# A change to a kernel

A Trainium2 kernel in raw Bass. Each change is traced through the code before it is run; then its result is given, and at the end why.

## The inputs

From the reference program:

~~~python
D_MODEL = 1024
BATCH = 1
SEQ = 1024
DEPTH = 2
ML_HEADS = 4
ML_DK = 64
ML_DV = 128
ML_CHUNK = 64
CONV_K = 4
GLA_HEADS = 4
GLA_DK = 64
GLA_DV = 128
GLA_CHUNK = 64
GLA_LOWRANK = 16
GLA_TAU = 16.0
ML_QK_W = ML_HEADS * ML_DK
ML_V_W = ML_HEADS * ML_DV
GLA_QK_W = GLA_HEADS * GLA_DK
GLA_V_W = GLA_HEADS * GLA_DV
AB_SPLITS = (2 * ML_QK_W, ML_V_W, ML_V_W, ML_HEADS, ML_HEADS, GLA_QK_W, GLA_QK_W, GLA_V_W, GLA_V_W, GLA_LOWRANK)
AB_IN = sum(AB_SPLITS)
AB_OUT = ML_V_W + GLA_V_W
SWA_Q_HEADS = 16
SWA_KV_HEADS = 2
SWA_HEAD_DIM = 64
SWA_GROUP = SWA_Q_HEADS // SWA_KV_HEADS
WINDOW = 128
ROT_DIM = SWA_HEAD_DIM // 4
ROPE_THETA = 500000.0
QKV_W = (SWA_Q_HEADS + 2 * SWA_KV_HEADS) * SWA_HEAD_DIM
N_GROUPS = 4
EXPERTS_PER_GROUP = 8
N_EXPERTS = N_GROUPS * EXPERTS_PER_GROUP
TOP_K = 2
D_FF_EXPERT = 512
MOE_BLOCK = 128
EPS = 1e-6
kernel_name = "hybrid_mlstm_gla_swa_hmoe"
F32 = jnp.float32
~~~

The reference program's inputs, by name, type and shape:

~~~text
x: float32 [1, 1024, 1024]
positions: int32 [1, 1024]
mix_norm: float32 [2, 1024]
ffn_norm: float32 [2, 1024]
final_norm: float32 [1024]
ab_w_in: float32 [1, 1024, 3096]
ab_conv_w: float32 [1, 4, 512]
ab_conv_b: float32 [1, 512]
ml_igate_b: float32 [1, 4]
ml_fgate_b: float32 [1, 4]
ml_head_norm: float32 [1, 512]
gla_w_lr_up: float32 [1, 16, 256]
gla_gate_b: float32 [1, 256]
gla_head_norm: float32 [1, 512]
ab_w_out: float32 [1, 1024, 1024]
swa_w_qkv: float32 [1, 1024, 1280]
swa_b_qkv: float32 [1, 1280]
swa_sinks: float32 [1, 16]
swa_w_o: float32 [1, 1024, 1024]
swa_b_o: float32 [1, 1024]
router_group_w: float32 [2, 1024, 4]
router_group_b: float32 [2, 4]
router_expert_w: float32 [2, 1024, 32]
router_expert_b: float32 [2, 32]
expert_w_gate: float32 [2, 32, 1024, 512]
expert_w_up: float32 [2, 32, 1024, 512]
expert_w_down: float32 [2, 32, 512, 1024]
~~~

## The kernel

This version passes the check below. Parts that the changes do not touch are left out, as marked.

~~~python
from contextlib import ExitStack
import concourse.bass as bass
from concourse import mybir
F32 = mybir.dt.float32
F32R = mybir.dt.float32r
I32 = mybir.dt.int32
U32 = mybir.dt.uint32
ALU = mybir.AluOpType
ACT = mybir.ActivationFunctionType
AX = mybir.AxisListType
ds = bass.ds
P = 128
BANK = 512
EPS = 1e-6
NEG = -1e30
# ... lines 16 to 20 left out
Q_HEADS, KV_HEADS, HEAD_DIM, WINDOW = 16, 2, 64, 128
# ... lines 22 to 25 left out
def bc(ap, axis, n):
    a = ap.unsqueeze(axis)
    shape = list(a.shape)
    shape[axis] = n
    return a.broadcast_to(shape)
# ... lines 31 to 59 left out
        self.hot, self.top = mem.sb("hot", [P, 2, 2, N_EXPERTS]), mem.sb("top", [P, 8, 8])
# ... lines 61 to 66 left out
        self.block_hot, self.work = exact[:, 256:768].rearrange("p (k l n) -> p k l n", k=2, l=LEVELS), x[:, 256:320].rearrange("p (k n) -> p k n", k=2)
        self.both, self.before = (exact[:, at:at + 128].rearrange("p (t e) -> p t e", t=4) for at in (768, 896))
        self.made, self.masked = y[:, 0:256], y[:, 256:288]
        self.group_top, self.full = y[:, 288:296], y[:, 318:326]
        self.group_at, self.chosen_at = y[:, 296:304].bitcast(U32), y[:, 304:312].bitcast(U32)
        self.place, self.slot, self.level = (y[:, at:at + 2].bitcast(I32) for at in (312, 314, 316))
# ... lines 73 to 93 left out
        last = v.tensor_scalar(R.before[:, 0], R.hot[:, 0, 0], 0.0, None, ALU.mult)
    else:
        last = v.tensor_tensor(R.before[:, t % 4], R.before[:, (t - 1) % 4].bitcast(F32), R.both[:, (t - 1) % 4].bitcast(F32), ALU.add)
# ... lines 97 to 113 left out
        last = v.scalar_tensor_tensor(R.block_hot[:, k], bc(c["iota"][:, 0:LEVELS], 2, N_EXPERTS), R.level[:, k:k + 1], bc(R.valued[:, k], 1, LEVELS), ALU.is_equal, ALU.mult)
# ... lines 115 to 122 left out
        last = mm(entered, R.slot_hot[:, k], R.block_hot[:, k].rearrange("p l n -> p (l n)"), start=(k == 0), stop=(k == 1))
# ... lines 124 to 155 left out
def experts(nc, keeper, c, A, layer, R, logits, weight, u_rows, y_rows, raw, raw_ready, over, after, ahead):
# ... lines 157 to 161 left out
    with ExitStack() as ctx:
# ... lines 163 to 173 left out
        (last_hi, last_lo), hot = split_tensor(mem, "last", [P, 1024]), mem.sb("hot", [P, 8, P], F32R)
# ... lines 175 to 177 left out
        g_top, g_sum, g_shift, top = mem.sb("g_top", [P, 8]), mem.sb("g_sum", [P, 8]), mem.sb("g_shift", [P, 8, 4]), mem.sb("top", [P, 2, 8])
# ... lines 179 to 262 left out
                    last = nc.tensor.transpose(x_turned[:, k], x_rows[j][:, k * P:(k + 1) * P], c["ident"][:])
# ... lines 264 to 292 left out
                    last = nc.tensor.transpose(hid_turned[:, k], hid[:, k * P:(k + 1) * P], c["ident"][:])
# ... lines 294 to 303 left out
                nc.tensor.transpose(x_turned[:, k % 4], c["ident"][:], c["ident"][:])
# ... lines 305 to 307 left out
                    last = nc.tensor.transpose(x_turned[:, k], x_rows[0][:, k * P:(k + 1) * P], c["ident"][:])
# ... lines 309 to 331 left out
                nc.tensor.transpose(x_turned[:, k % 4], c["ident"][:], c["ident"][:])
            down_of(E - 1, (last_pair, 6))
        def scalar(act):
            def make_hi(unit):
                act.wait_ge(raw_ready[raw_slot(unit)], loaded_count(unit))
                act.wait_ge(unit_done, number(unit) + 1)
                nc.scalar.activation(split[split_slot(unit)][0][:], raw[raw_slot(unit)][:], ACT.Copy).then_inc(hi_ready, 1)
            def x_high(e):
                act.wait_ge(x_turned_s, e + 1)
                nc.scalar.activation(x_hi[:], x_turned[:], ACT.Copy).then_inc(x_hi_s, 1)
# ... lines 342 to 345 left out
            def hid_high(e):
                act.wait_ge(hid_turned_s, e + 2)
                nc.scalar.activation(hid_hi[:], hid_turned[:], ACT.Copy).then_inc(hid_hi_s, 1)
            def copy_y(e, j, down_unit):
                act.wait_ge(unit_done, done_count(down_unit))
                act.wait_ge(y_free, e + 1)
                nc.scalar.activation(y[j][:], y_out[:], ACT.Copy).then_inc(y_copied, 1)
# ... lines 353 to 355 left out
            nc.scalar.activation(top[:, 1], top[:, 1], ACT.Exp).then_inc(powered, 1)
            for half, (turned, done) in enumerate(((first_turned, first_hi), (x_turned_s, x_hi_s))):
                act.wait_ge(turned, 1)
                nc.scalar.activation(x_hi[:, 4 * half:4 * half + 4], x_turned[:, 4 * half:4 * half + 4], ACT.Copy).then_inc(done, 1)
# ... lines 360 to 389 left out
            for cols in row_halves:
                nc.scalar.activation(last_hi[:, cols], y_out[:, cols], ACT.Copy, scale=w_slot[:] if weighted else 1.0).then_inc(last_hi_made, 1)
# ... lines 392 to 394 left out
        def vector(dve):
# ... lines 396 to 418 left out
            v.tensor_tensor(g_shift[:], logits[:, :, 0:4], bc(g_top[:], 2, 4), ALU.subtract).then_inc(shifted, 1)
# ... lines 420 to 445 left out
                v.tensor_tensor(last_parts[:].rearrange("p (t n) -> p t n", t=8), bc(c["ident"][:], 1, 8), bc(w_last[:], 2, P), ALU.mult)\
# ... lines 447 to 490 left out
        def multiply_last(t, outs, first, halves=(0, 1)):
# ... lines 492 to 511 left out
def experts_over(nc, keeper, c, A, layer, R, u_rows, y_rows):
# ... lines 513 to 516 left out
    with ExitStack() as ctx:
        mem = Memory(nc, ctx, f"over{layer}", keeper)
        mem.sb("first", [P, 3 * 2048])
        x_rows, x_cols = mem.sb("x_rows", [P, 1024]), mem.sb("x_cols", [P, 8, P])
        silu, hid, y = mem.sb("silu", [P, BANK]), mem.sb("hid", [P, BANK]), mem.sb("y", [P, 1024])
        up, hid_cols = mem.sb("up", [P, 8, BANK]), mem.sb("hid_cols", [P, 4, P])
        mem.sb("pad", [P, 7 * BANK])
        gate, down = mem.sb("gate", [P, 8, BANK]), mem.sb("down", [P, 4, 1024])
# ... lines 525 to 529 left out
        def each_block(engine, body, first=None, last=None):
# ... lines 531 to 567 left out
        def tensor(pe):
            pe.sem_inc(s["y_made"], 1)
            def body(b, e):
                pe.wait_ge(s["gathered"], 16 * b + 16)
                for k in range(8):
                    last = nc.tensor.transpose(x_turned[:, k], x_rows[:, k * P:(k + 1) * P], c["ident"][:])
# ... lines 574 to 576 left out
                for w, out in ((gate, gate_out), (up, up_out)):
# ... lines 578 to 581 left out
                for k in range(4):
                    last = nc.tensor.transpose(hid_turned[:, k], hid[:, k * P:(k + 1) * P], c["ident"][:])
                last.then_inc(s["hid_turned_"], 1)
                pe.wait_ge(s["hid_cols_"], b + 1)
                for half in range(2):
                    for k in range(4):
                        last = nc.tensor.matmul(y_out[:, half * BANK:(half + 1) * BANK], hid_cols[:, k],
                                                down[:, k, half * BANK:(half + 1) * BANK], start=(k == 0), stop=(k == 3))
                last.then_inc(s["y_made"], 1)
            each_block(pe, body)
        def scalar(act):
            def body(b, e):
# ... lines 594 to 597 left out
                nc.scalar.activation(y[:], y_out[:], ACT.Copy).then_inc(s["y_copied"], 1)
# ... lines 599 to 647 left out
            second.vector(dve)
def make_constants(nc, mem, A):
    c = {}
# ... lines 651 to 657 stand in the diff
        ("gate_bias", [P, 8], F32), ("sinks", [P, Q_HEADS], F32),
        ("lr_up", [LR_LOW + LOWRANK + 1, GLA_HEADS * DK], F32), ("router_b", [P, 2, ROUTED], F32),
    ):
# ... lines 661 to 666 left out
    for name, src, n in params:
        row_loads.append((slice(at, at + n), src.rearrange("(k p) -> k p", p=P)))
# ... lines 669 to 672 left out
    loads = [
# ... lines 674 to 676 left out
        (c["lr_up"][0:LOWRANK, :], A["gla_w_lr_up"][0]),
        (c["lr_up"][LR_LOW:LR_LOW + LOWRANK, :], A["gla_w_lr_up"][0]),
        (c["lr_up"][LR_LOW + LOWRANK:LR_LOW + LOWRANK + 1, :], A["gla_gate_b"]),
    ]
    for layer in range(2):
        loads.append((c["router_b"][:, layer, 0:4], broadcast_row(A["router_group_b"][layer], P)))
        loads.append((c["router_b"][:, layer, GROUP_COLS:ROUTED], broadcast_row(A["router_expert_b"][layer], P)))
# ... lines 684 to 690 stand in the diff
    nc.gpsimd.iota(c["token2"][:], pattern=[[2 * P, 8]], base=0, channel_multiplier=2, allow_small_or_imprecise_dtypes=True)
    pool.drain()
    down, up = ([[-1, P]], 1), ([[1, P]], -1)
    for name, (pattern, step), op, fill in (
        ("ident", down, ALU.not_equal, 1.0), ("tri", up, ALU.is_ge, 0.0),
        ("tri_gla", up, ALU.is_ge, 0.0), ("causal_add", down, ALU.is_ge, NEG),
    ):
        nc.gpsimd.affine_select(out=c[name][:], in_=c[name][:], pattern=pattern, compare_op=op, fill=fill,
# ... lines 699 to 707 stand in the diff
    nc.gpsimd.memset(c["tri_gla"][0:GLA_CHUNK, GLA_CHUNK:P], 0.0)
    for group in range(N_GROUPS):
        nc.gpsimd.memset(c["group"][:, PER_GROUP * group:PER_GROUP * (group + 1)], float(group))
# ... lines 711 to 714 left out
def layer0(nc, c, A, h, row_loads, const_loads, logits, router, gate_rows, u_rows, R, raw_ring, ring_ready, ahead):
    T, SLOTS, RAW, UNITS = 8, 3, 3, 9
    with ExitStack() as ctx:
# ... lines 718 to 748 left out
        prob, prob_t = mem.sb("prob", [P, BANK]), mem.sb("prob_t", [P, BANK])
# ... lines 750 to 766 left out
        fabs, lexp, logf, bcum, r, top, m_prev, big_m, carried, m_last = (part_of(64 + 32 * j, 4) for j in range(10))
        neg_m, floor, s_inter, k_weight, decay = (small(x) for x in ("neg_m", "floor", "s_inter", "k_weight", "decay"))
        mean, shift, den, den_intra, inv = (small(x) for x in ("mean", "shift", "den", "den_intra", "inv"))
# ... lines 770 to 772 left out
        root, scale, square = mem.sb("root", [P, T]), mem.sb("scale", [P, T]), c["causal_add"]
        pairs = [mem.ps(f"pair{j}", [P, 1024]) for j in range(4)]
        bank = lambda n: pairs[n // 2][:, (n % 2) * BANK:(n % 2 + 1) * BANK]
        x_turned = [chunks(pairs[2 + j][:]) for j in range(2)]
        EVEN, ODD, C_, AB = (bank(n) for n in (4, 5, 6, 7))
        by_row_half = pairs[2][:].rearrange("p (o w a n) -> p o w a n", o=2, w=2, a=2)
        ml_scores, gla_scores, gla_out = by_row_half[:, :, 0], by_row_half[:, :, 1], by_row_half[:, :, 0]
        chunk_states = [x[:, 256:512] for x in (EVEN, ODD)]
        P_, Q_ = bank(2), bank(3)
# ... lines 782 to 811 left out
        GATES, VALUES, N, GROUPS = 16, 32, 48, 24
        value = lambda t, mixer, a, b: h[:, t, mixer * BANK + a:mixer * BANK + b]
        span = lambda t: slice(P * t, P * (t + 1))
        place = lambda i: (i + 5) % UNITS
        taken_after = lambda n: n if n <= GATES else n - (VALUES - GATES)
        with nc.Block() as block:
            @block.sync
            def _(sp):
# ... lines 820 to 869 left out
                for t in range(T):
# ... lines 871 to 879 left out
                    if t + 3 == T:
                        sp.wait_ge(s["gla_made"], T)
                        sp.wait_ge(s["prob_made"], T)
# ... lines 883 to 887 left out
            def _(pool):
# ... lines 889 to 932 left out
                g.tensor_tensor(router[:], router[:], bc(c["ffn_gain0"], 2, ROUTED), ALU.mult).then_inc(s["router_scaled"], 1)
# ... lines 934 to 941 left out
            def _(pe):
# ... lines 943 to 946 left out
                        nc.tensor.transpose(bank(3)[:, (k % 4) * P:(k % 4 + 1) * P], c["ident"][:], c["ident"][:])
# ... lines 948 to 953 left out
                        last = nc.tensor.transpose(x_turned[t % 2][:, k], rows[t % 2][:, k * P:(k + 1) * P], c["ident"][:])
# ... lines 955 to 1000 left out
                        last = nc.tensor.transpose(if_turned[:, t], small_cols[rows_, span(t)], c["ident"][rows_, rows_])
# ... lines 1002 to 1018 left out
                        last = nc.tensor.transpose(bank(6 + t % 2)[:, span(head)], bc(r[:, t, head], 1, P), c["ident"][:])
# ... lines 1020 to 1029 left out
                def carry(t):
                    pe.wait_ge(s["m_made"], t + 1)
                    pe.wait_ge(s["spread_taken"], T)
                    mm(bank(6)[:, 0:4], c["last_row"][:], carried[:, t], start=True, stop=True).then_inc(s["m_carried"], 1)
                def last_m():
                    pe.wait_ge(s["big_m_made"], 1)
                    mm(bank(7)[:, 0:32], c["last_row"][:], big_m[:].rearrange("p t h -> p (t h)"), start=True, stop=True).then_inc(s["last_made"], 1)
                def scores(t):
# ... lines 1038 to 1051 left out
                    last.then_inc(s["scored"], 1)
                def turn_keys(t):
# ... lines 1054 to 1056 left out
                    else:
                        pe.wait_ge(s["prob_copied"], t)
                    for a in range(2):
                        nc.tensor.transpose(C_[:, a * P:(a + 1) * P], qk[:, 2 + a, span(t)], c["ident"][:])
                    for a in range(2):
                        last = nc.tensor.transpose(C_[:, 256 + a * P:256 + (a + 1) * P], k_end[t % 2][:, a], c["ident"][:])
                    last.then_inc(s["k_turned"], 1)
                def turn_prob(t):
                    pe.wait_ge(s["prob_made"], t + 1)
                    pe.wait_ge(s["k_end_copied"], t + 1)
                    for j in range(4):
                        last = nc.tensor.transpose(C_[:, j * P:(j + 1) * P], prob[:, j * P:(j + 1) * P], c["ident"][:])
                    last.then_inc(s["prob_turned"], 1)
# ... lines 1070 to 1099 left out
                def ml_intra(t):
                    pe.wait_ge(s["prob_copied"], t + 1)
# ... lines 1102 to 1123 left out
                def turn_out(u, half):
# ... lines 1125 to 1127 left out
                    if u == MIXED:
                        if half == 0:
                            pe.wait_ge(s["prob_copied"], T)
# ... lines 1131 to 1141 left out
                        last = nc.tensor.transpose(out_bank(u, half)[:, (k % 4) * P:(k % 4 + 1) * P], h[:, u, k * P:(k + 1) * P], c["ident"][:])
# ... lines 1143 to 1175 left out
                        last = nc.tensor.transpose(row_bank(u, half)[:, (k % 4) * P:(k % 4 + 1) * P], h[:, u, k * P:(k + 1) * P], c["ident"][:])
# ... lines 1177 to 1253 left out
                        nc.tensor.transpose(ODD[:, (k % 4) * P:(k % 4 + 1) * P], c["ident"][:], c["ident"][:])
# ... lines 1255 to 1293 left out
                nc.tensor.transpose(bank(0)[:, 0:60], channel_rows, c["ident"][0:60, 0:60]).then_inc(s["by_channel_turned"], 1)
# ... lines 1295 to 1334 left out
            def _(act):
# ... lines 1336 to 1339 left out
                def x_root(t):
# ... lines 1341 to 1343 left out
                    a.activation(root[:, t:t + 1], c["sums"][:, t:t + 1], ACT.Sqrt, bias=c["eps"][:], scale=1.0 / 1024).then_inc(s["rooted"], 1)
                def u_high(t):
                    act.wait_ge(s["turned_u"], t + 1)
                    a.activation(u_hi[:, t], x_turned[t % 2], ACT.Copy).then_inc(s["u_hi_made"], 1)
                def unit_high(i):
# ... lines 1349 to 1356 left out
                    a.activation(unit_hi[:, place(i)], raw[i % RAW][:], ACT.Copy, scale=c["mix_gain0"][:, i % 8:i % 8 + 1]).then_inc(s["unit_hi_made"], 1)
                def copy_small(half):
# ... lines 1359 to 1362 left out
                    for rows_ in (slice(0, LR_LOW + LOWRANK), slice(IF_HIGH, IF_LOW + 8)):
                        a.activation(small_cols[rows_, half * BANK:(half + 1) * BANK], x[rows_], ACT.Copy).then_inc(s["small_copied"], 1)
# ... lines 1365 to 1370 left out
                def decays(i):
# ... lines 1372 to 1376 left out
                    a.activation(g_exp[:, pair, 8 * half:8 * half + 8], bank(4 + i % 2).rearrange("p (c t) -> p c t", t=GLA_CHUNK)[:, :, GLA_CHUNK - 1],
                                 ACT.Exp).then_inc(s["sums_taken"], 1)
# ... lines 1379 to 1415 left out
                a.activation(lexp[:], lexp[:], ACT.Ln, bias=1.0).then_inc(s["gates_log"], 1)
                a.activation(z_log, z_log, ACT.Ln, bias=1.0).then_inc(s["z_logged"], 1)
# ... lines 1418 to 1452 left out
                def copy_k_end(t):
# ... lines 1454 to 1456 left out
                    a.activation(k_end_rows[:], C_[:, 256:512], ACT.Copy).then_inc(s["k_end_copied"], 1)
                def copy_prob(t):
                    act.wait_ge(s["prob_turned"], t + 1)
                    if t >= 1:
                        act.wait_ge(s["ml_made"], t)
                    a.activation(prob_t[:], C_, ACT.Copy).then_inc(s["prob_copied"], 1)
                def w_high(k):
                    act.wait_ge(w_ready[k], 16)
                    a.activation(w_hi[:, k], w_raw[:, k], ACT.Copy, scale=c["y_gain"][:, k:k + 1]).then_inc(s["w_hi_made"], 1)
# ... lines 1466 to 1472 left out
                def copy_gla(t):
                    act.wait_ge(s["gla_made"], t + 1)
                    a.activation(value(t, 1, 0, BANK).rearrange("p (a o d) -> p o a d", a=2, o=2), gla_out, ACT.Copy).then_inc(s["gla_copied"], 1)
                    act.drain()
                def squares(t):
# ... lines 1478 to 1481 left out
                    for head in range(4):
                        a.activation(square[:], value(t, 0, head * DV, (head + 1) * DV), ACT.Square, bias=shift[:, t, head:head + 1],
                                     accum_out=spread[:, t, head:head + 1])
                        act.drain()
                    a.activation(rstd[:, t], spread[:, t], ACT.Sqrt, bias=c["eps"][:], scale=1.0 / DV).then_inc(s["spread_done"], 1)
# ... lines 1487 to 1496 left out
                def out_high(u, half):
# ... lines 1498 to 1500 left out
                    a.activation(o_hi[:, 4 * half:4 * half + 4], chunks(out_bank(u, half)), ACT.Copy).then_inc(s["o_hi_made"], 1)
                def h_root(u):
# ... lines 1503 to 1505 left out
                    a.activation(root[:, u:u + 1], c["sums"][:, u:u + 1], ACT.Sqrt, bias=c["eps"][:], scale=1.0 / 1024).then_inc(s["h_rooted"], 1)
                def router_cols(u, half):
# ... lines 1508 to 1510 left out
                    a.activation(r_cols[:, 4 * half:4 * half + 4], chunks(row_bank(u, half)), ACT.Copy).then_inc(s["r_cols_made"], 1)
                def scale_last_rows():
# ... lines 1513 to 1515 left out
                    a.activation(rows_b, rows_b, ACT.Copy, scale=scale[:, T - 1:T]).then_inc(s["last_rows_scaled"], 1)
# ... lines 1517 to 1562 left out
                for u in range(2):
                    act.wait_ge(ring_ready[u], 16)
                    a.activation(ahead.w_hi[u][:], raw_ring[u][:], ACT.Copy).then_inc(ahead.hi_ready, 1)
            @block.vector
            def _(dve):
# ... lines 1568 to 1605 left out
                def mask_r(t):
                    dve.wait_ge(s["spread_made"], t + 1)
                    v.tensor_tensor(shifted[:, t], heads(bank(6 + t % 2)), bc(c["causal_add"][:], 1, 4), ALU.add).then_inc(s["spread_taken"], 1)
# ... lines 1609 to 1733 left out
                def weighted_keys(t):
# ... lines 1735 to 1737 left out
                    by_head = lambda x: x.rearrange("p (h d) -> p h d", h=4)
                    v.scalar_tensor_tensor(by_head(k_rows[:]), by_head(C_[:, 0:256]), DK ** -0.5, bc(k_weight[:, t], 2, DK), ALU.mult, ALU.mult)\
                        .then_inc(s["k_rows_made"], 1)
                def probabilities(t):
                    dve.wait_ge(s["scored"], t + 1)
                    dve.wait_ge(s["shift_made"], t + 1)
                    if t >= 1:
                        dve.wait_ge(s["prob_turned"], t)
# ... lines 1746 to 1748 left out
                    last.then_inc(s["prob_made"], 1)
# ... lines 1750 to 1769 left out
                def combine_ml(t):
# ... lines 1771 to 1787 left out
                    v.reciprocal(inv[:, t], den[:, t]).then_inc(s["comb_made"], 1)
# ... lines 1789 to 1839 left out
                    last = v.scalar_tensor_tensor(logits[:, u], logits_at(u), scale[:, u:u + 1], c["router_b"][:, 0], ALU.mult, ALU.add)
# ... lines 1841 to 1942 left out
def layer1(nc, keeper, before, c, A, h, weight, y_rows, logits, router, u_rows, R, raw_ring, ring_ready, S, ahead):
    n_q, n_kv, half = Q_HEADS * HEAD_DIM, KV_HEADS * HEAD_DIM, ROT // 2
    n_qk, n_heads = n_q + n_kv, Q_HEADS + KV_HEADS
    GROUPS, PER, T = 4, 4, 8
    LAST = GROUPS * T
    OUT = PER * HEAD_DIM
    W_O_HIGH_AT = {1: (0, 1), 2: (2, 3), 3: (4, 5), 4: (6, 7)}
    W_O_LOW_AT = {1: (0,), 2: (1, 2), 3: (3, 4), 4: (5, 6), 5: (7,)}
    with ExitStack() as ctx:
# ... lines 1952 to 1954 left out
            first.sb("before", [P, 5 * 2048])
            o_hi, o_lo = split_tensor(first, "o", [P, 8, P])
        with ExitStack() as under:
            first = Memory(nc, under, "l1v", keeper)
            first.sb("before", [P, 4 * 2048])
            kv_first = first.sb("kv_first", [P, 1024], F32R)
            first.sb("bias", [P, 1024])
# ... lines 1962 to 1980 left out
        with ExitStack() as under:
            first = Memory(nc, under, "l1s", keeper)
            split_work = [first.sb(f"work{j}", [P, 1024], F32R) for j in range(7)]
        work = [mem.sb(f"work{j}", [P, 1024]) for j in range(7)]
        work, split_work = [[x[n] for n in (3, 4, 0, 5, 6, 1, 2)] for x in (work, split_work)]
# ... lines 1986 to 1990 left out
        root, scale, neg_sinks = mem.sb("root", [P, T]), mem.sb("scale", [P, T]), mem.sb("neg_sinks", [P, Q_HEADS])
        top, neg_top, total, sink_part = ([mem.sb(f"{x}{j}", [P, PER]) for j in range(3)] for x in ("top", "neg_top", "total", "sink_part"))
        newton = mem.sb("newton", [P, 1])
        inv = [mem.sb(f"inv{j}", [P, PER]) for j in range(3)]
# ... lines 1995 to 2005 stand in the diff
        wide = [mem.ps(f"wide{j}", [P, 3 * BANK]) for j in range(2)]
        proj = [w[:, 0:2 * BANK] for w in wide]
        k_turn = [w[:, n_qk + n_kv:n_qk + n_kv + P] for w in wide]
        scores, out, product, Q_ = wide[0][:, 0:2 * BANK], wide[0][:, 2 * BANK:], wide[1][:, 0:2 * BANK], wide[1][:, 2 * BANK:]
        four = lambda x: x.rearrange("p (k n) -> p k n", k=4)
        row_bank = lambda u, half: Q_ if u < T - 2 else scores[:, half * BANK:(half + 1) * BANK]
        logits_at = lambda u: Q_[:, 0:ROUTED] if u < T - 2 else turned[:, 4 * (u - T + 2), 0:ROUTED]
        ranks_at = lambda t: Q_[:, 64:64 + N_EXPERTS] if t < T - 2 else out[:, 64:64 + N_EXPERTS] if t < T - 1 else turned[:, 0, 64:64 + N_EXPERTS]
        entered_at = lambda t: (out if t in (T - 3, T - 1) else Q_)[:, 128:128 + TABLE]
        counted = product[:, 0:N_EXPERTS]
# ... lines 2016 to 2022 stand in the diff
        w_ready, y_ready, stored = ([mem.sem(f"{n}{j}") for j in range(k)] for n, k in (("w_ready", 4), ("y_ready", 4), ("stored", 3)))
        w_in, w_o = A["swa_w_qkv"][0].rearrange("(k p) n -> p k n", p=P), A["swa_w_o"][0].rearrange("(k p) n -> p k n", p=P)
# ... lines 2025 to 2031 left out
        y.insert(1, [work[0][:], work[2][:]])
        y_slot = lambda t: 0 if t == 0 else 1 + (t - 1) % 3
        squares = lambda t: bias_o if t == 0 else y[y_slot(t)][0] if t < 4 else work[0][:]
        def w_high(act, u):
            act.wait_ge(w_ready[u], 16)
            before.until_last_unit(act, 4 + u // 2)
            for k in (2 * u, 2 * u + 1):
                last = nc.scalar.activation(w_hi[:, k], w_in_raw[u][:, k % 2], ACT.Copy, scale=c["mix_gain1"][:, k:k + 1])
# ... lines 2040 to 2059 left out
        def vector_early(dve):
# ... lines 2061 to 2076 left out
            v.tensor_scalar(neg_sinks[:], c["sinks"][:], -1.0, None, ALU.mult)
# ... lines 2078 to 2136 left out
        def gpsimd(pool):
# ... lines 2138 to 2171 left out
            g.tensor_tensor(router[:], router[:], bc(c["ffn_gain1"], 2, ROUTED), ALU.mult).then_inc(s["router_scaled"], 1)
# ... lines 2173 to 2195 left out
        def tensor(pe):
# ... lines 2197 to 2200 left out
                        last = nc.tensor.transpose(turned[:, k], h[:, 0, k * P:(k + 1) * P], c["ident"][:])
                    last.then_inc(s[signal], 1)
            def turn_u(t):
                pe.wait_ge(s["combined"], t + 1)
                pe.wait_ge(s["lo_made"], t)
                for k in range(8):
                    last = nc.tensor.transpose(turned[:, k], h[:, t, k * P:(k + 1) * P], c["ident"][:])
                last.then_inc(s["u_turned"], 1)
            def split_product(out_cols, hi, lo, w_done, part=range(8)):
                for k in part:
                    if w_done is not None:
                        pe.wait_ge(s["w_split"], w_done + k // 2)
                    for b in range(2):
                        cols = slice(b * BANK, (b + 1) * BANK)
# ... lines 2215 to 2256 left out
            def turn_first_queries():
                pe.wait_ge(s["lo_made"], T)
                for k in range(8):
                    last = nc.tensor.transpose(turned[:, k], q[:, 0, k * P:(k + 1) * P], c["ident"][:])
                last.then_inc(s["q_turned"], 1)
            def turn_k(t, dst):
# ... lines 2263 to 2265 left out
                nc.tensor.transpose(dst, q[:, t, n_q:n_qk], c["ident"][:]).then_inc(s["k_turned"], 1)
            def score(G):
                n, g = G // GROUPS, G % GROUPS
                if G == 0:
                    pe.wait_ge(s["taken"], 2 * (T - 1))
                else:
                    pe.wait_ge(s["masked_made"], G)
                if n == 0:
                    pe.wait_ge(s["q_copied"], 1)
                else:
                    pe.wait_ge(s["q_next"], G - GROUPS + 1)
                pe.wait_ge(s["keys_made"], n + 1)
                blocks = range(0 if n else 1, 2)
                for i in range(2):
                    for odd in range(2):
                        part = slice(HEAD_DIM * odd, HEAD_DIM * (odd + 1))
                        at = (2 * odd + i) * 2 * P
                        last = nc.tensor.matmul(scores[:, at + blocks[0] * P:at + 2 * P], q_cols[n % 2][part, 2 * g + i], keys[part, g // 2, n + blocks[0]:n + 2],
# ... lines 2284 to 2303 stand in the diff
                    pe.wait_ge(s["keys_made"], T - 1)
                else:
                    pe.wait_ge(s["o_lo_made"], G)
                    if G <= LAST - GROUPS:
# ... lines 2308 to 2316 stand in the diff
                if n < T - 1:
                    pe.wait_ge(s["rotated"], n + 2)
                    for i in range(2):
                        last = nc.tensor.transpose(out[:, OUT + i * P:OUT + (i + 1) * P], q[:, n + 1, (2 * g + i) * P:(2 * g + i + 1) * P],
                                                   c["ident"][:])
                last.then_inc(s["out_ready"], 1)
            def project_out(u, b, first, end):
                hi, lo = o_halves[u % 2]
                cols = slice(b * BANK, (b + 1) * BANK)
                for k in range(first, end):
                    if k % 2 == 0 and b == 0:
                        pe.wait_ge(s["o_lo_made"], GROUPS * u + k // 2 + 1)
# ... lines 2329 to 2338 left out
            def turn_rows(u, half):
# ... lines 2340 to 2347 left out
                elif u == T - 2:
                    pe.wait_ge(s["masked_made"], LAST)
# ... lines 2350 to 2352 left out
                for k in range(4 * half, 4 * half + 4):
                    last = nc.tensor.transpose(dst[:, (k % 4) * P:(k % 4 + 1) * P], h[:, u, k * P:(k + 1) * P], c["ident"][:])
                last.then_inc(s["r_turned"], 1)
            def route_product(u, part=range(8)):
# ... lines 2357 to 2363 stand in the diff
                    last = nc.tensor.matmul(logits_at(u), r_cols[:, k], router[:, k], start=(k == 0), stop=(k == 7))
                if k == 7:
                    last.then_inc(s["r_made"], 1)
# ... lines 2367 to 2369 left out
            def enter(t):
                pe.wait_ge(s["marked"], t + 1)
                if t == T - 3:
                    pe.wait_ge(s["o_lo_made"], LAST)
                    pe.wait_ge(s["q_next"], LAST - GROUPS)
                enter_tokens(nc.tensor.matmul, R, entered_at(t)).then_inc(s["entered"], 1)
            def count():
                nc.tensor.matmul(counted, c["ones_exact"][:], R.both[:, (T - 1) % 4], start=True, stop=False)
                nc.tensor.matmul(counted, c["ones_exact"][:], R.before[:, (T - 1) % 4], start=False, stop=True).then_inc(s["counted"], 1)
# ... lines 2379 to 2385 stand in the diff
                if w >= 0 and (g, late) == (0, 0):
                    turn_rows(w, 0)
                if w >= 0 and (g, late) == (2, 0):
# ... lines 2389 to 2393 left out
                if u >= 0:
                    first, end = (units if u else first_units)[g, late]
# ... lines 2396 to 2429 left out
            def early_turns(n):
                for k in range(n):
                    nc.tensor.transpose(spare[:, (k % 4) * P:(k % 4 + 1) * P], c["ident"][:], c["ident"][:])
# ... lines 2433 to 2446 left out
            for n in range(T):
                for g in range(GROUPS):
                    G = GROUPS * n + g
                    if 1 < G < LAST - 2:
# ... lines 2451 to 2463 left out
        def scalar(act):
            a = nc.scalar
            def root_of(t):
# ... lines 2467 to 2469 left out
                a.activation(squares(t), h[:, t], ACT.Square, accum_out=c["sums"][:, t:t + 1])
                act.drain()
                a.activation(root[:, t:t + 1], c["sums"][:, t:t + 1], ACT.Sqrt, bias=c["eps"][:], scale=1.0 / 1024).then_inc(s["rooted"], 1)
            def u_high(t):
                act.wait_ge(s["u_turned"], t + 1)
                if t >= 2:
                    act.wait_ge(s["qkv_made"], t - 1)
                a.activation(u_hi[t % 2], turned[:], ACT.Copy).then_inc(s["hi_made"], 1)
            def w_o_high(k):
# ... lines 2479 to 2507 stand in the diff
                if n >= 2 and g == 0:
                    act.wait_ge(s["o_made"], 2 * (n - 1))
                a.activation(o_halves[n % 2][0][:, 2 * g:2 * g + 2], out[:, 0:2 * P].rearrange("p (k q) -> p k q", k=2), ACT.Copy).then_inc(s["o_hi_made"], 1)
            def next_queries(G):
                n, g = G // GROUPS, G % GROUPS
                if G == 0:
                    act.wait_ge(s["qkv_made"], T)
                a.activation(q_cols[(n + 1) % 2][:, 2 * g:2 * g + 2], out[:, OUT:BANK].rearrange("p (k q) -> p k q", k=2), ACT.Copy).then_inc(s["q_next"], 1)
            def h_squares(u):
                act.wait_ge(s["h_made"], 2 * u + 2)
                a.activation(r_rows[u] if u + 1 < T else work[0][:], h[:, u], ACT.Square, accum_out=c["sums"][:, u:u + 1]).then_inc(s["h_squared"], 1)
            def router_cols(u, half):
# ... lines 2520 to 2524 left out
                a.activation(r_cols[:, 4 * half:4 * half + 4], four(row_bank(u, half)), ACT.Copy).then_inc(s["r_cols_made"], 1)
            def scale_last_rows():
# ... lines 2527 to 2529 left out
                a.activation(rows_b, rows_b, ACT.Copy, scale=scale[:, T - 1:T]).then_inc(s["last_rows_scaled"], 1)
            w_high(act, 2)
            for half, done, signal in ((0, "half_turned", "half_hi"), (1, "u_turned", "hi_made")):
                part = slice(4 * half, 4 * half + 4)
                act.wait_ge(s[done], 1)
                a.activation(u_hi[0][:, part], turned[:, part], ACT.Copy).then_inc(s[signal], 1)
            w_high(act, 3)
            act.wait_ge(s["kv_ready"], 16)
            for k in range(8):
                last = a.activation(kv_hi(k), w_kv[:, k], ACT.Copy, scale=c["mix_gain1"][:, k:k + 1])
# ... lines 2540 to 2542 left out
                root_of(t)
                u_high(t)
# ... lines 2545 to 2560 stand in the diff
                out_high(G)
                if G < LAST - GROUPS:
# ... lines 2563 to 2570 stand in the diff
                    w_o_high(W_O_HIGH_AT[G][1])
            for u in (T - 2, T - 1):
                router_cols(u, 0)
                h_squares(u)
                act.drain()
                a.activation(root[:, u:u + 1], c["sums"][:, u:u + 1], ACT.Sqrt, bias=c["eps"][:], scale=1.0 / 1024).then_inc(s["h_rooted"], 1)
# ... lines 2577 to 2579 left out
            for u in range(2):
                act.wait_ge(ring_ready[u], 16)
                a.activation(ahead.w_hi[u][:], raw_ring[u][:], ACT.Copy).then_inc(ahead.hi_ready, 1)
        def vector(dve):
# ... lines 2584 to 2597 left out
            def last_in():
                dve.drain()
                for half, signal in enumerate(("half_in", "combined")):
                    cols = slice(half * BANK, (half + 1) * BANK)
# ... lines 2602 to 2610 left out
            def first_low():
                dve.wait_ge(s["combined"], 1)
                for half, done, signal in ((0, "half_hi", "half_lo"), (1, "hi_made", "lo_made")):
                    part = slice(4 * half, 4 * half + 4)
                    dve.wait_ge(s[done], 1)
                    v.tensor_tensor(u_lo[0][:, part], turned[:, part], u_hi[0][:, part].bitcast(F32), ALU.subtract).then_inc(s[signal], 1)
            def u_low(t):
                dve.wait_ge(s["hi_made"], t + 1)
                v.tensor_tensor(u_lo[t % 2], turned[:], u_hi[t % 2].bitcast(F32), ALU.subtract).then_inc(s["lo_made"], 1)
# ... lines 2620 to 2626 left out
            def store_keys(t, src):
                dve.wait_ge(s["k_turned"], t + 1)
                for kv in range(KV_HEADS):
                    for odd in range(2):
# ... lines 2631 to 2662 stand in the diff
                if n < T - 1:
                    dve.wait_ge(s["q_next"], G + 1)
                else:
                    dve.wait_ge(s["o_hi_made"], G + 1)
                v.tensor_tensor(lo[:, 2 * g:2 * g + 2], out[:, 0:2 * P].rearrange("p (k q) -> p k q", k=2), hi[:, 2 * g:2 * g + 2].bitcast(F32), ALU.subtract).then_inc(s["o_lo_made"], 1)
            def residual(u, b):
                part = slice(b * BANK, (b + 1) * BANK)
# ... lines 2670 to 2690 left out
            def take_logits(u, t_ranked, t_entered):
# ... lines 2692 to 2697 left out
                last = v.scalar_tensor_tensor(logits[:, u], logits_at(u), scale[:, u:u + 1], c["router_b"][:, 1], ALU.mult, ALU.add)
# ... lines 2699 to 2742 left out
            store_keys(T - 2, k_turn[0])
            mask(1)
            denominators(0)
# ... lines 2746 to 2752 stand in the diff
                    mask(2)
# ... lines 2754 to 2761 stand in the diff
                    store_keys(T - 1, k_turn[1])
                if g == 0 and w >= 0:
                    residual(w, 1)
# ... lines 2765 to 2783 left out
            out_low(LAST - 1)
# ... lines 2785 to 2816 left out
def finish(nc, keeper, before, c, A, h, weight, y_rows, out, S):
    T, ACC, both = 8, 4, (2, 4, 6)
    with ExitStack() as ctx:
# ... lines 2820 to 2822 left out
        scale, root = mem.sb("scale", [P, T]), mem.sb("root", [P, T])
# ... lines 2824 to 2851 left out
                        nc.tensor.transpose(acc[3][:, at:at + P], c["ident"][:], c["ident"][:])
# ... lines 2853 to 2877 left out
        def scalar(act):
            for t in range(T):
# ... lines 2880 to 2882 left out
                nc.scalar.activation(root[:, t:t + 1], c["sums"][:, t:t + 1], ACT.Sqrt, bias=c["eps"][:], scale=1.0 / 1024).then_inc(rooted, 1)
        def vector(dve):
# ... lines 2885 to 2892 left out
            def normed(t):
# ... lines 2894 to 2953 left out
~~~

## The check

Each version is built for the chip and then run in the instruction-level simulator with its race detector on. The run must end, and the outputs must be finite and agree with the reference within bounds. A version can fail by a data race, a semaphore race, a deadlock, NaN or inf, wrong values, a read of memory that it has not written, or a refusal by the build. The simulator fills memory that was never written with NaN and refuses most reads of bytes that still belong to an earlier tile.

## Change 1, to the kernel above

~~~diff
--- before.py
+++ after.py
@@ -651,7 +651,7 @@
     for name, shape, dt in (
         ("ident", [P, P], F32), ("tri", [P, P], F32), ("tri_strict", [P, P], F32R), ("ones_exact", [P, P], F32R),
         ("tri_gla", [P, P], F32), ("causal_add", [P, P], F32), ("last_row", [P, P], F32),
-        ("swa_add", [P, 2, P], F32),
+        ("band", [P, 2, P], F32),
         ("iota", [P, P], F32), ("token2", [P, 8], F32), ("eps", [P, 1], F32), ("sums", [P, 8], F32),
         ("group", [P, N_EXPERTS], F32), ("value", [P, 2, 8], F32), ("limits", [P, LEVELS + 1], F32),
         ("by_channel", [P, 60], F32),
@@ -684,7 +684,7 @@
     return c, row_loads, loads
 def fill_patterns(nc, c, pool, router):
     for name, value in (("ident", 0.0), ("eps", EPS), ("ones_exact", 1.0), ("tri", 1.0), ("tri_gla", 1.0 / GLA_TAU),
-                        ("causal_add", 0.0), ("last_row", 0.0), ("swa_add", 0.0), ("lr_up", 0.0), ("router_b", NEG)):
+                        ("causal_add", 0.0), ("last_row", 0.0), ("band", 1.0), ("lr_up", 0.0), ("router_b", NEG)):
         nc.gpsimd.memset(c[name][:].bitcast(F32), value)
     nc.gpsimd.memset(router[:, :, 4:GROUP_COLS], 0.0)
     nc.gpsimd.iota(c["iota"][:], pattern=[[1, P]], base=0, channel_multiplier=0, allow_small_or_imprecise_dtypes=True)
@@ -699,9 +699,9 @@
                                 base=0, channel_multiplier=step)
     nc.gpsimd.affine_select(out=c["last_row"][:], in_=c["last_row"][:], pattern=[[0, P]], compare_op=ALU.is_gt,
                             fill=1.0, base=P - 1, channel_multiplier=-1)
-    for slot, (pattern, step), op in ((0, up, ALU.is_gt), (1, down, ALU.is_ge)):
-        part = c["swa_add"][:, slot]
-        nc.gpsimd.affine_select(out=part, in_=part, pattern=pattern, compare_op=op, fill=NEG,
+    for slot, (pattern, step), op in ((0, down, ALU.is_gt), (1, up, ALU.is_ge)):
+        part = c["band"][:, slot]
+        nc.gpsimd.affine_select(out=part, in_=part, pattern=pattern, compare_op=op, fill=0.0,
                                 base=0, channel_multiplier=step)
     pool.drain()
     nc.gpsimd.tensor_tensor(c["tri_strict"][:], c["tri"][:], c["ident"][:], ALU.subtract)
@@ -1995,11 +1995,13 @@
         R.scratch(work[6][:], split_work[6][:], turning[:, 0:384])
         chunks = lambda x: x.rearrange("p (k n) -> p k n", k=8)
         heads4 = lambda x: x.rearrange("p (h b n) -> p h b n", h=PER, b=2)
+        by_head = lambda x: x.rearrange("p (h n) -> p h n", h=PER)
         kv_high = [x.rearrange("p (k n) -> p k n", k=4) for x in (kv_first[:], split_work[1][:])]
         kv_hi, kv_lo = lambda k: kv_high[k // 4][:, k % 4], lambda k: kv_low[:, k]
         u_hi, u_lo = ([chunks(split_work[first + 2 * j][:]) for j in range(2)] for first in (3, 4))
         q_cols, prob_t = [chunks(work[j][:]) for j in range(2)], work[2][:]
-        masked = [work[n][:] for n in (3, 4, 5)]
+        masked = [work[n][:, 0:BANK] for n in (3, 4, 5)]
+        turned_at = lambda G: turned[:, PER * (G % 2):PER * (G % 2 + 1)]
         r_rows = [q[:, t + 2, 0:1024] for t in range(5)] + [raw_ring[4][:, 0:1024], late[:, 1], late[:, 2]]
         r_cols = chunks(bias_o)
         turned = mem.ps("turned", [P, 8, P])
@@ -2016,7 +2018,7 @@
         names = ("pos_ready", "bias_ready", "bias_o_ready", "kv_ready", "router_ready", "gain_ready", "reduced", "sines", "tables",
                  "rows_in", "last_in", "half_in", "half_turned", "half_hi", "half_lo", "combined", "rooted", "u_turned", "hi_made", "lo_made", "kv_hi_made", "kv_lo_made", "w_hi_made", "w_split",
                  "qkv_made", "taken", "rotated", "h_biased", "k_turned", "keys_made", "q_turned", "q_copied",
-                 "scored", "masked_made", "tops_made", "prob_made", "inv_made", "even_normed", "odd_normed", "early_turned", "early_copied", "prob_turned", "prob_copied", "out_ready", "q_next",
+                 "scored", "own_copied", "masked_made", "tops_made", "prob_made", "inv_made", "normed", "prob_turned", "prev_made", "own_made", "out_ready", "q_next",
                  "o_hi_made", "o_lo_made", "o_made", "h_made", "h_squared", "h_rooted", "h_scaled", "r_rows_made", "r_turned", "r_cols_made",
                  "r_made", "router_scaled", "last_gained", "last_rows_scaled", "logits_made", "chosen", "ranked", "marked", "entered", "counted")
         s = {n: mem.sem(n) for n in names}
@@ -2284,20 +2286,14 @@
                                                 start=True, stop=True)
                 last.then_inc(s["scored"], 1)
             def turn(G):
-                n = G // GROUPS
-                pe.wait_ge(s["even_normed"], G + 1)
-                pe.wait_ge(s["odd_normed"], G + 1)
+                pe.wait_ge(s["normed"], G + 1)
                 if G == 0:
                     pe.wait_ge(s["q_copied"], 1)
-                p_of = heads4(masked[G % 3])
-                for b in range(0 if n else 1, 2):
-                    if b == 0 and G > GROUPS:
-                        pe.wait_ge(s["early_copied"], G - GROUPS)
-                    if b == 1 and G > 0:
-                        pe.wait_ge(s["prob_copied"], G)
-                    for i in range(PER):
-                        last = nc.tensor.transpose(turned[:, PER * b + i], p_of[:, i, b], c["ident"][:])
-                    last.then_inc(s["prob_turned" if b else "early_turned"], 1)
+                if G > 1:
+                    pe.wait_ge(s["own_made"], G - 1)
+                for i in range(PER):
+                    last = nc.tensor.transpose(turned_at(G)[:, i], by_head(masked[G % 3])[:, i], c["ident"][:])
+                last.then_inc(s["prob_turned"], 1)
             def weigh(G):
                 n, g = G // GROUPS, G % GROUPS
                 if G == 0:
@@ -2308,9 +2304,9 @@
                         pe.wait_ge(s["q_next"], G)
                 for b in range(0 if n else 1, 2):
                     if b == 0:
-                        pe.wait_ge(s["early_copied"], G - GROUPS + 1)
+                        pe.wait_ge(s["prev_made"], G - GROUPS + 1)
                     else:
-                        pe.wait_ge(s["prob_copied"], G + 1)
+                        pe.wait_ge(s["own_made"], G + 1)
                     for odd in range(2):
                         last = nc.tensor.matmul(out[HEAD_DIM * odd:HEAD_DIM * (odd + 1), 0:2 * P], vals[:, n + b - 1, (g // 2) * HEAD_DIM:(g // 2 + 1) * HEAD_DIM],
                                                 prob_t[:, (PER * b + 2 * odd) * P:(PER * b + 2 * odd + 2) * P], start=(b == 0 or n == 0), stop=(b == 1))
@@ -2357,7 +2353,7 @@
                 if u == 0:
                     pe.wait_ge(s["router_scaled"], 1)
                 if u == T - 2:
-                    pe.wait_ge(s["prob_copied"], LAST)
+                    pe.wait_ge(s["own_made"], LAST)
                 for k in part:
                     if k % 4 == 0:
                         pe.wait_ge(s["r_cols_made"], 2 * u + (2 if u + 1 < T else k // 4 + 1))
@@ -2379,7 +2375,7 @@
             def idle_turns(n):
                 for k in range(n):
                     nc.tensor.transpose(product[:, BANK + (k % 4) * P:BANK + (k % 4 + 1) * P], c["ident"][:], c["ident"][:])
-            units = {(0, 0): (0, 3), (0, 1): (3, 4), (1, 0): (4, 7), (1, 1): (7, 8), (2, 0): (8, 9), (2, 1): (9, 10), (3, 0): (10, 14), (3, 1): (14, 16)}
+            units = {(0, 0): (0, 2), (0, 1): (2, 4), (1, 0): (4, 6), (1, 1): (6, 8), (2, 0): (8, 10), (2, 1): (10, 12), (3, 0): (12, 14), (3, 1): (14, 16)}
             first_units = {(0, 0): (0, 1), (0, 1): (1, 2), (1, 0): (2, 4), (1, 1): (4, 5), (2, 0): (5, 8), (2, 1): (8, 10), (3, 0): (10, 13), (3, 1): (13, 16)}
             def between(n, g, late):
                 u, w = n - 1, n - 2
@@ -2479,29 +2475,23 @@
                 act.wait_ge(w_ready[k // 2], 32)
                 a.activation(w_hi[:, k], w_raw[:, k], ACT.Copy).then_inc(s["w_hi_made"], 1)
             def exponents(G):
-                j, first = G % 3, 0 if G >= GROUPS else P
+                j = G % 3
                 act.wait_ge(s["tops_made"], G + 1)
                 for i in range(PER):
-                    span = slice(i * 2 * P + first, (i + 1) * 2 * P)
-                    a.activation(masked[j][:, span], masked[j][:, span], ACT.Exp, bias=neg_top[j][:, i:i + 1], accum_out=total[j][:, i:i + 1])
+                    own = by_head(masked[j])[:, i]
+                    a.activation(own, own, ACT.Exp, bias=neg_top[j][:, i:i + 1], scale=HEAD_DIM ** -0.5, accum_out=total[j][:, i:i + 1])
                 a.activation(sink_part[j][:], sink_part[j][:], ACT.Exp).then_inc(s["prob_made"], 1)
-            def norm_even(G):
-                j, first = G % 3, 0 if G >= GROUPS else P
+            def norms(G):
+                j = G % 3
                 act.wait_ge(s["inv_made"], G + 1)
-                for i in range(2):
-                    span = slice(i * 2 * P + first, (i + 1) * 2 * P)
-                    last = a.activation(masked[j][:, span], masked[j][:, span], ACT.Copy, scale=inv[j][:, i:i + 1])
-                last.then_inc(s["even_normed"], 1)
-            def copy_turned(G):
-                if G >= 1:
-                    act.wait_ge(s["out_ready"], G)
-                for b in range(0 if G >= GROUPS else 1, 2):
-                    if b == 0:
-                        act.wait_ge(s["early_turned"], G - GROUPS + 1)
-                    else:
-                        act.wait_ge(s["prob_turned"], G + 1)
-                    part = slice(PER * b, PER * (b + 1))
-                    a.activation(prob_t.rearrange("p (k q) -> p k q", q=P)[:, part], turned[:, part], ACT.Copy).then_inc(s["prob_copied" if b else "early_copied"], 1)
+                for i in range(PER):
+                    own = by_head(masked[j])[:, i]
+                    last = a.activation(own, own, ACT.Copy, scale=inv[j][:, i:i + 1])
+                last.then_inc(s["normed"], 1)
+            def copy_own(G):
+                act.wait_ge(s["scored"], G + 1)
+                act.wait_ge(s["prob_turned"], G - 2)
+                a.activation(by_head(masked[G % 3]), heads4(scores)[:, :, 1], ACT.Copy).then_inc(s["own_copied"], 1)
             def out_high(G):
                 n, g = G // GROUPS, G % GROUPS
                 act.wait_ge(s["out_ready"], G + 1)
@@ -2545,16 +2535,17 @@
             act.wait_ge(s["q_turned"], 1)
             a.activation(q_cols[0], turned[:], ACT.Copy).then_inc(s["q_copied"], 1)
             exponents(0)
-            norm_even(0)
+            norms(0)
             exponents(1)
             for G in range(LAST):
                 g, w = G % GROUPS, G // GROUPS - 2
+                if 1 < G < LAST - 2:
+                    copy_own(G + 2)
                 if w >= 0 and g < 2:
                     router_cols(w, g)
-                copy_turned(G)
+                if G < LAST - 1:
+                    norms(G + 1)
                 if G == 0:
-                    norm_even(1)
-                if G == 1:
                     exponents(2)
                 if G in W_O_HIGH_AT:
                     w_o_high(W_O_HIGH_AT[G][0])
@@ -2563,8 +2554,6 @@
                     next_queries(G)
                 if 0 < G < LAST - 2:
                     exponents(G + 2)
-                if 0 < G < LAST - 1:
-                    norm_even(G + 1)
                 if w >= 0 and g == 0:
                     h_squares(w)
                 if G in W_O_HIGH_AT:
@@ -2631,32 +2620,36 @@
                         last = v.tensor_copy(keys[HEAD_DIM * odd:HEAD_DIM * (odd + 1), kv, t + 1], src[HEAD_DIM * kv:HEAD_DIM * (kv + 1)])
                 last.then_inc(s["keys_made"], 1)
             def mask(G):
-                g, j, first = G % GROUPS, G % 3, 0 if G >= GROUPS else 1
-                by_head = lambda x: x.rearrange("p (h b k) -> p h b k", h=PER, b=2)[:, :, first:].rearrange("p h b k -> p h (b k)")
-                dve.wait_ge(s["scored"], G + 1)
-                if G >= 3:
-                    dve.wait_ge(s["prob_turned"], G - 2)
-                v.scalar_tensor_tensor(by_head(masked[j]), by_head(scores), HEAD_DIM ** -0.5, bc(c["swa_add"][:, first:].rearrange("p b k -> p (b k)"), 1, PER), ALU.mult, ALU.add)\
-                    .then_inc(s["masked_made"], 1)
+                g, j = G % GROUPS, G % 3
+                if G < GROUPS:
+                    dve.wait_ge(s["scored"], G + 1)
+                    if G >= 3:
+                        dve.wait_ge(s["prob_turned"], G - 2)
+                    v.scalar_tensor_tensor(by_head(masked[j]), bc(c["tri_strict"][:].bitcast(F32), 1, PER), NEG, heads4(scores)[:, :, 1], ALU.mult, ALU.add)\
+                        .then_inc(s["masked_made"], 1)
+                else:
+                    dve.wait_ge(s["own_copied"], G - GROUPS + 1)
+                    v.copy_predicated(by_head(masked[j]), bc(c["tri_strict"][:].bitcast(U32), 1, PER), heads4(scores)[:, :, 0]).then_inc(s["masked_made"], 1)
                 dve.drain()
                 v.tensor_reduce(top[j][:], by_head(masked[j]), AX.X, ALU.max)
                 dve.drain()
                 ordered = lambda x: x[:, PER * g:PER * (g + 1)].rearrange("p (i o) -> p o i", o=2)
                 pairs = lambda x: x[:].rearrange("p (o i) -> p o i", o=2)
-                v.scalar_tensor_tensor(pairs(neg_top[j]), pairs(top[j]), -1.0, ordered(neg_sinks), ALU.mult, ALU.min)
+                v.scalar_tensor_tensor(pairs(neg_top[j]), pairs(top[j]), -HEAD_DIM ** -0.5, ordered(neg_sinks), ALU.mult, ALU.min)
                 dve.drain()
                 v.tensor_tensor(pairs(sink_part[j]), ordered(c["sinks"]), pairs(neg_top[j]), ALU.add).then_inc(s["tops_made"], 1)
             def denominators(G):
-                j, first = G % 3, 0 if G >= GROUPS else P
+                j = G % 3
                 dve.wait_ge(s["prob_made"], G + 1)
                 v.tensor_tensor(inv[j][:], total[j][:], sink_part[j][:], ALU.add)
                 dve.drain()
                 v.reciprocal(inv[j][:], inv[j][:]).then_inc(s["inv_made"], 1)
-                dve.drain()
-                for i in range(2, PER):
-                    span = slice(i * 2 * P + first, (i + 1) * 2 * P)
-                    last = v.tensor_scalar(masked[j][:, span], masked[j][:, span], inv[j][:, i:i + 1], None, ALU.mult)
-                last.then_inc(s["odd_normed"], 1)
+            def band_probs(G):
+                dve.wait_ge(s["prob_turned"], G + 1)
+                if G >= 1:
+                    dve.wait_ge(s["out_ready"], G)
+                for b in range(0 if G >= GROUPS else 1, 2):
+                    v.tensor_tensor(by_head(prob_t[:, b * BANK:(b + 1) * BANK]), turned_at(G), bc(c["band"][:, b], 1, PER), ALU.mult).then_inc(s["own_made" if b else "prev_made"], 1)
             def out_low(G):
                 n, g = G // GROUPS, G % GROUPS
                 hi, lo = o_halves[n % 2]
@@ -2746,7 +2739,10 @@
             for G in range(LAST):
                 n, g = G // GROUPS, G % GROUPS
                 u, w = n - 1, n - 2
-                if G == 0 or G == LAST - 2:
+                if G == 0:
+                    denominators(1)
+                band_probs(G)
+                if 0 < G < LAST - 1:
                     denominators(G + 1)
                 if G == 0:
                     take_qkv(T - 1)
@@ -2754,8 +2750,6 @@
                     mask(3)
                 if 1 < G < LAST - 2:
                     mask(G + 2)
-                if 0 < G < LAST - 2:
-                    denominators(G + 1)
                 if G < LAST - 1:
                     out_low(G)
                 if G == 3:
~~~

### Trace

1. Hunks in order.
 - `swa_add` becomes `band`, same [P, 2, P] F32 shape; it is filled with 1.0 and then masked to 0.0.
 - `by_head` and `turned_at` are added; `masked` shrinks to 512 columns of work[3..5].
 - Semaphores: five go (`even_normed`, `odd_normed`, `early_turned`, `early_copied`, `prob_copied`) and four come (`own_copied`, `normed`, `prev_made`, `own_made`).
 - `turn` makes four transposes into bank G%2 of `turned`; `weigh` and `route_product` wait on the new names; `units` is rebalanced.
 - ACT: `exponents` gains a scale, `norms` does all heads, `copy_own` is new, `copy_turned` goes, and the loop is reordered.
 - DVE: `mask` merges two key blocks, `denominators` loses its products, `band_probs` writes `prob_t`, and the loop is reordered.

2. Is folding 256 key columns into 128 the same attention? With window 128, query p sees own keys j<=p and previous keys j>p. Each j is used once. `tri` keeps j-p>=0 and `tri_strict` subtracts the identity, so it is 1 for j>p. `copy_predicated` replaces own scores by previous ones exactly there. For n=0, tri_strict*NEG + score leaves -1e30 there; times 0.125 it still exponentiates to 0, and no inf arises.

3. After the transpose, the partition is key k and the free index is query q. Slot 0 uses `down` = ([[-1, P]], 1) with is_gt, which keeps k>q: previous. Slot 1 uses `up` = ([[1, P]], -1) with is_ge, which keeps q>=k: own. `weigh` pairs b=0 with vals[n-1] and b=1 with vals[n], through `vals[:, n + b - 1`. The values agree.

4. Scale. `top` is now raw, `neg_top` = min(-0.125*top, -sink), because Python reads `-HEAD_DIM ** -0.5` as -(64**-0.5). Exp then uses 0.125*x + neg_top. The sink part is unscaled as before. This is consistent.

5. Operands. `mask` and `band_probs` each take one PSUM tensor and one SBUF tensor, within the limit of one PSUM tensor input that the Trainium skill's PSUM page gives VectorE. The predicate is a 4-byte bitcast of 1.0 or 0.0. `band` and `tri_strict` are written by Pool under those names in `fill_patterns`. `causal_add` is reused as scratch in layer0; is `tri_strict`? No printed line writes it again. `turned_at` names `turned` before its assignment, but the lambda is evaluated later.

6. `turned` slots. G=0 writes bank 0 after q_copied 1; G=1 writes bank 1, later on the same PE queue; G=2 rewrites bank 0 after own_made>=1, that is band_probs(0); G=31 waits own_made>=30. For G>=4 the own product follows the previous one on the DVE queue, which the Trainium skill's tensor page calls strict FIFO. PE fills bank (G+1)%2 while DVE reads bank G%2, so there is no bank conflict. Late logits in `turned` wait own_made 32.

7. `masked` slots. copy_own(G) runs for G=4..31 and waits prob_turned>=G-2, so turn(G-3) has read the slot. At loop trip 2, copy_own(4) fills slot 1 after prob_turned>=2, so turn(1) is done. mask(4) waits own_copied>=1; mask(31) waits 28 and there are 28 copies. mask(3) still waits prob_turned>=1. First trips write all 512 columns, so nothing unwritten is read.

8. `scores`. score(G+1) waits masked_made>=G+1, and mask(G) follows own_copied for the same G. Both the ACT and the DVE reads are therefore over, and they do not overlap each other.

9. `prob_t`. band_probs(G) waits out_ready>=G, so weigh(G-1) has read it. weigh(G) waits own_made>=G+1 and, for G>=4, prev_made>=G-3; prev_made rises from G=4, so G=31 needs 28 and gets 28. In n=0 only the b=1 half is written and read. Its first writer moves from ACT to DVE, but still after prob_turned 1.

10. Small arrays. denominators(G) follows exponents(G), which comes after norms(G-3) on ACT, so `inv[j]` is free. The drain removed after the reciprocal guarded the products that are gone; norms waits inv_made.

11. Counts. norms: 0, then 1..31. exponents: 0, 1, 2, then 3..31. denominators: 0, 1, then 2..31 (G=30 gives the last). masks: 0..3, then 4..31. Each once.

12. Does a middle trip close a cycle? At G=10 PE starts with `if 1 < G < LAST - 2:`; the body is left out, but by the counts score(12) belongs to this trip. It needs masked_made 12, from mask(11) in DVE trip 9. ACT copy_own(12) needs scored 13. norms(11) needs denominators(11), which sits behind band_probs(10), which needs turn(10), fed by norms(10) from ACT trip 9. mask(12) then frees exponents(12), after out_high(10). out_low(10) needs q_next 11. No cycle. Last: norms(31) at trip 30 follows denominators(31), whose exponents(31) ran at trip 29.

13. First trip. DVE: denominators(1), band_probs(0), take_qkv(7), mask(2), mask(3), out_low(0). ACT: norms(1), exponents(2), out_high(0), next_queries(0). exponents(2) now precedes out_high(0), so score(2) must not lie behind weigh(1). The old DVE order already put mask(2) and mask(3) before out_low(0), which weigh(1) needs, so score(2) and score(3) are earlier. Could score(3) stand before turn(0)? It would need mask(2), now behind band_probs(0), which needs turn(0). The PE lines that place score(3) are left out; this stays open.

14. `units` cover 0..16 without straddling 8; unit 7 still ends at (1, 1), and k=6 needs o_lo_made 4u+4, met by then.

15. Forecast. No printed line gives a fault. The riskiest new access is band_probs reading `turned` beside the next transpose; `pe.wait_ge(s["own_made"], G - 1)` and the alternating banks close it. The left-out placement of score(3) is the remaining risk, as a deadlock. A pass is expected.

Verdict before the run: it passes the check (chance of passing: 84 in 100).

### Result

The version passed the check. It also gave the right result on a Trainium2 chip.

## Why change 1 passed

A near version deadlocked:

~~~text
DeadlockException: Deadlock detected!
simulate(): machine quiescent with 19 timeline(s) still parked — deadlock:
  Core 0: DVE waits for ACT, ACT waits for DVE.
  The program has branches, so an instruction said to be still to come may never run.
  Core 0: DVE is stuck at I-10268 (TensorTensor, kernel.py:2644): l1_prob_made (Sem195) is 2 and must b
~~~

From that version to this one:

~~~diff
--- before.py
+++ after.py
@@ -2546,5 +2546,5 @@
                 if G < LAST - 1:
                     norms(G + 1)
-                if G == 1:
+                if G == 0:
                     exponents(2)
                 if G in W_O_HIGH_AT:
~~~

The place most easily broken is the second trip of the ACT loop. There `norms(G + 1)` is norms(2), and it waits for `inv_made` 3. That count comes from denominators(2) on DVE, which waits for `prob_made` 3, and the third `prob_made` is raised by exponents(2) on ACT. The code's rule is therefore that exponents(2) must stand before norms(2) in ACT's in-order queue.

`if G == 0:` over `exponents(2)` keeps this: trip 0 issues norms(1), then exponents(2). Its own need, `tops_made` 3, comes from mask(2), which DVE reaches in trip 0 after denominators(1) and band_probs(0).

The near version has `if G == 1:` there. norms(2) then precedes exponents(2) in trip 1, so ACT waits for DVE and DVE for ACT. The message matches: DVE stands at a TensorTensor with `l1_prob_made` at 2, raised by exponents(0) and exponents(1). The message is cut before the value required; by the code it is 3, and the TensorTensor is the first instruction of denominators(2).

Later trips are safe because exponents(G + 2) runs in trip G, and norms(G + 2) comes only in trip G + 1.

The trace in hindsight. The forecast was right. Step 13 came nearest the deciding place: its trip-0 ACT list has exponents(2) after norms(1). It did not go on to trip 1, where norms(2) needs exponents(2) already issued. Step 11 counts each call once but not this order, and step 12 traces trip 10 and the end only, and states that exponents runs before norms only for the end (exponents(31) at trip 29). The reason for passing is thus only partly given.



Step 13's open doubt about score(3), and step 12's placing of score(12) in trip 10, rested on left-out PE lines; the completed run shows that no deadlock arises there. Step 14's "met by then" is likewise backed by the run.

To carry over. When a software-pipelined loop moves a waiting call such as `norms(G + 1)` to an earlier point in its trip, check for the first trips that the same queue has already issued the call that feeds the wait through the other engine.
